# A change to a kernel

A Trainium2 kernel in raw Bass. Each change is traced through the code before it is run; then its result is given, and at the end why.

## The inputs

From the reference program:

~~~python
D_MODEL = 1024
BATCH = 1
SEQ = 512
DEPTH = 2
DEC_BATCH = 8
DEC_SEQ = 4
PAST_LEN = 4096
PAGE_SIZE = 128
N_MIXERS = 2
N_LRU = (DEPTH + 1) // 2
N_GDN = DEPTH // 2
CONV_W = 4
LRU_WIDTH = D_MODEL
LRU_BLOCKS = 4
LRU_BW = LRU_WIDTH // LRU_BLOCKS
LRU_C = 8.0
GDN_HEADS = 8
GDN_DK = 128
GDN_DV = 128
GDN_QK = GDN_HEADS * GDN_DK
GDN_VW = GDN_HEADS * GDN_DV
GDN_CONV_DIM = 2 * GDN_QK + GDN_VW
GDN_IN_DIM = GDN_CONV_DIM + GDN_VW + 2 * GDN_HEADS
GDN_CHUNK = 64
MEM_LEN = 256
XA_HEADS = 4
XA_HD = D_MODEL // XA_HEADS
D_FF = 3 * D_MODEL
N_EXPERTS = 8
TOP_K = 2
D_FF_EXPERT = D_FF // 2
DN_ALPHA = (2 * DEPTH) ** 0.25
DN_BETA = (8 * DEPTH) ** -0.25
LN_EPS = 1e-5
RMS_EPS = 1e-6
kernel_name = "hybrid_rglru_gdn_memxattn_decode_step"
~~~

The reference program's inputs, by name, type and shape:

~~~text
x_prompt: float32 [1, 512, 1024]
x_sample: float32 [8, 4, 1024]
mem_prompt: float32 [1, 256, 1024]
state_lru_h: float32 [1, 8, 1024]
state_lru_conv: float32 [1, 8, 3, 1024]
state_gdn_s: float32 [1, 8, 8, 128, 128]
state_gdn_conv: float32 [1, 8, 3, 3072]
cache_mem_k: float32 [2, 8, 256, 4, 256]
cache_mem_v: float32 [2, 8, 256, 4, 256]
ln_g: float32 [2, 3, 1024]
ln_b: float32 [2, 3, 1024]
xa_wq: float32 [2, 1024, 1024]
xa_wk: float32 [2, 1024, 1024]
xa_wv: float32 [2, 1024, 1024]
xa_wo: float32 [2, 1024, 1024]
lru_w_in: float32 [1, 1024, 2048]
lru_conv_w: float32 [1, 4, 1024]
lru_conv_b: float32 [1, 1024]
lru_gate_w: float32 [1, 4, 256, 512]
lru_gate_b: float32 [1, 4, 512]
lru_lambda: float32 [1, 1024]
lru_w_out: float32 [1, 1024, 1024]
gdn_w_in: float32 [1, 1024, 4112]
gdn_conv_w: float32 [1, 4, 3072]
gdn_a_log: float32 [1, 8]
gdn_dt_bias: float32 [1, 8]
gdn_norm_g: float32 [1, 128]
gdn_w_out: float32 [1, 1024, 1024]
ffn_w_gu: float32 [1, 1024, 6144]
ffn_w_down: float32 [1, 3072, 1024]
moe_router: float32 [1, 1024, 8]
moe_w_gu: float32 [1, 8, 1024, 3072]
moe_w_down: float32 [1, 8, 1536, 1024]
~~~

## The kernel

This version passes the check below. Parts that the changes do not touch are left out, as marked.

~~~python
import concourse.bass as bass
from concourse import mybir
from contextlib import ExitStack
P = 128
D, KT = 1024, 8
TP, NB, TS = 512, 8, 4
NS = NB * TS
T = TP + NS
HT = T // 2
CW, HIST = 4, 3
EXTP = HIST + TP
SEG = HIST + TS
# ... lines 13 to 16 left out
GH, C, NC = 8, 128, 4
NT = NC + 1
# ... lines 19 to 23 left out
CAPS = (208, 192, 168, 160, 144, 136, 128, 128)
CAP = max(CAPS)
CMAX = max(CAPS)
# ... lines 27 to 31 left out
EARLY = 3
# ... lines 33 to 41 left out
PICKED, GATHERED = 6, 2
# ... lines 43 to 57 left out
_TABS = [("ident", 128), ("ones", 128), ("mincl", 128), ("levels", LEVELS * 128), ("smincl", 32), ("smask", NB)]
# ... lines 59 to 82 left out
    start, before = chain.base + chain.k, chain.total
# ... lines 84 to 97 left out
def trunk(nc, I, O):
    F, R = mybir.dt.float32, mybir.dt.float32r
    ALU, ACT, AX = mybir.AluOpType, mybir.ActivationFunctionType, mybir.AxisListType
    MUL, ADD, SUB = ALU.mult, ALU.add, ALU.subtract
    ds = bass.ds
    with ExitStack() as ctx:
# ... lines 104 to 120 left out
        hl = sb("hl", [P, FT, T], R)
        WORK = 15200
        work = sb("work", [P, WORK])
        base_work = nc.sbuf_base - 4 * WORK
        lnsq = sb("lnsq", [P, 2, T])
        lnr = sb("lnr", [P, T])
        ps = ctx.enter_context(nc.psum_tensor("ps", [P, 8, 512], F))
        moe_x = nc.alloc_sbuf_tensor_at("moe_x", [P, 2 * KT * T], F, offset=at_x)
        moe_h = nc.alloc_sbuf_tensor_at("moe_h", [P, 2 * FT * T], F, offset=at_h)
        moe_wh = nc.alloc_sbuf_tensor_at("moe_wh", [P, SPLITS, KT, P], R, offset=at_x)
        moe_wl = nc.alloc_sbuf_tensor_at("moe_wl", [P, SPLITS, KT, P], R, offset=at_x + 4 * SPLITS * KT * P)
        rows_x = nc.dram_tensor("rows_x", (ROWS, D), F, kind="Internal").ap()
        rows_y = nc.dram_tensor("rows_y", (ROWS, D), F, kind="Internal").ap()
        def carve(arena=work, room=WORK):
            at = [0]
            def take(*shape):
                n = 1
                for s in shape:
                    n *= s
                v = arena[:, at[0]:at[0] + n]
                at[0] += n
                assert at[0] <= room, at[0]
                if len(shape) == 2:
                    v = v.rearrange("p (a b) -> p a b", b=shape[1])
                if len(shape) == 3:
                    v = v.rearrange("p (a b c) -> p a b c", b=shape[1], c=shape[2])
                return v
            return take
        def pc(name, a=0, b=None):
            lo, hi = PO[name]
            return par[:, lo + a:(hi if b is None else lo + b)]
        def tc(name, a=0, b=None):
            lo, hi = TO[name]
            return tab[:, lo + a:(hi if b is None else lo + b)]
        ident, ones = tc("ident"), tc("ones")
        def pair(i):
            return ps[:, 2 * i:2 * i + 2, 0:HT]
        def two(v):
            return v.rearrange("p (h c) -> p h c", h=2)
        w_in = [sem(f"w_in{j}") for j in range(RAW)]
        w_split = sem("w_split")
        w_used = sem("w_used")
        dve_chain, act_chain = sem("dve_chain"), sem("act_chain")
        pool_hi = sem("pool_hi")
        passed = sem("passed")
        ld_x, ld_par, ld_tab = sem("ld_x"), sem("ld_par"), sem("ld_tab")
        x_split_h, x_split_l = sem("x_split_h"), sem("x_split_l")
        out_done = sem("out_done")
        lru_gw_in = sem("lru_gw_in")
        lru_ext, lru_conv = sem("lru_ext"), sem("lru_conv")
        lru_gate_full, lru_gate_ev = sem("lru_gate_full"), sem("lru_gate_ev")
        lru_gelu, lru_act, lru_dve, lru_y, lru_yh = (sem("lru_gelu"), sem("lru_act"), sem("lru_dve"),
                                                     sem("lru_y"), sem("lru_yh"))
        lru_sp, lru_cst = sem("lru_sp"), sem("lru_cst")
        z_ready = sem("z_ready")
        z_sum, z_pw, z_acc, z_sq, z_var, z_mean = sem("z_sum"), sem("z_pw"), sem("z_acc"), sem("z_sq"), sem("z_var"), sem("z_mean")
        ln_sum, ln_d, ln_sq, ln_var, ln_std, ln_n, ln_x, ln_xh, ln_xl = (
            sem("ln_sum"), sem("ln_d"), sem("ln_sq"), sem("ln_var"), sem("ln_std"), sem("ln_n"),
            sem("ln_x"), sem("ln_xh"), sem("ln_xl"))
        mem_in, kv_ev = sem("mem_in"), sem("kv_ev")
        q_ev, c_in, c_used = sem("q_ev"), [sem(f"c_in{i}") for i in range(RING)], sem("c_used")
        ss_pe, ss_act, ss_dve = sem("ss_pe"), sem("ss_act"), sem("ss_dve")
        S_PROBT, S_OUTT = 1, 2
        S_EXP, S_SPREAD, S_OUT, S_HIGH = 1, 2, 3, 4
        S_QUERY, S_MAX, S_PROB, S_LOW = 1, 2, 3, 4
        pa_s, pa_max, pa_exp, pa_p, pa_tr, pa_pt, pa_o, pa_oh, pa_ol = (
            sem("pa_s"), sem("pa_max"), sem("pa_exp"), sem("pa_p"), sem("pa_tr"), sem("pa_pt"),
            sem("pa_o"), sem("pa_oh"), sem("pa_ol"))
        f_silu, f_h, f_hh, f_hl, f_y = sem("f_silu"), sem("f_h"), sem("f_hh"), sem("f_hl"), sem("f_y")
# ... lines 190 to 196 stand in the diff
        t_tr, t_h = sem("t_tr"), sem("t_h")
        m_sent, m_in, m_x, m_xe = sem("m_sent"), [sem("m_in0"), sem("m_in1")], sem("m_x"), sem("m_xe")
        m_wh, WH = lru_gate_full, 4 * BLK
        m_wl, WL = lru_gate_ev, 4 * BLK
        m_half, HALF = lru_act, 4 * BLK
        m_sum, SUM = lru_dve, 6 * BLK
        m_xl, XL = lru_ext, 2 * BLK
        m_hf, HF = lru_conv, 2 * BLK
        m_hp, HP0 = lru_gelu, 2 * BLK
        PER = FT + KT
        m_silu, m_h, m_yt, m_tr, m_ye, m_out = (sem("m_silu"), sem("m_h"), sem("m_yt"), sem("m_tr"),
                                                sem("m_ye"), sem("m_out"))
        c_in_y, c_stat, c_rstd, c_norm, c_tr, c_ev = ([sem(f"c_in_y{t}") for t in range(NT)], sem("c_stat"),
                                                      sem("c_rstd"), sem("c_norm"), sem("c_tr"), sem("c_ev"))
        act_chain2, dve_chain2 = sem("act_chain2"), sem("dve_chain2")
        b_pe = sem("b_pe")
        b_act, b_dve = sem("b_act"), sem("b_dve")
        BETA, RATE, GROWN = 1, 2, 3
        ARGUMENT, SUMS, ROWED, COLUMNS = 1, 2, 3, 5
        d_row, d_hist, d_s0, d_ext, d_z, d_conv, d_silu, d_cso = (
            sem("d_row"), sem("d_hist"), sem("d_s0"), sem("d_ext"), sem("d_z"), sem("d_conv"), sem("d_silu"),
            sem("d_cso"))
        d_tma = sem("d_tma")
        d_sq, d_ss, d_std, d_qk, d_tm, d_qg, d_egr = (sem("d_sq"), sem("d_ss"), sem("d_std"), sem("d_qk"),
                                                      sem("d_tm"), sem("d_qg"), sem("d_egr"))
        d_at, d_tt, d_uu, d_log = sem("d_at"), sem("d_tt"), sem("d_uu"), sem("d_log")
        d_kk, d_arg, d_dt, d_bl, d_pt, d_pte, d_ut, d_ute, d_wt, d_wte = (
            sem("d_kk"), sem("d_arg"), sem("d_dt"), sem("d_bl"), sem("d_pt"), sem("d_pte"),
            sem("d_ut"), sem("d_ute"), sem("d_wt"), sem("d_wte"))
        d_vn, d_vne, d_o, d_s, d_oe = sem("d_vn"), sem("d_vne"), sem("d_o"), sem("d_s"), sem("d_oe")
        d_svt, d_svte, d_svn, d_svne, d_so, d_sds, d_ssn, d_kdm = (
            sem("d_svt"), sem("d_svte"), sem("d_svn"), sem("d_svne"), sem("d_so"), sem("d_sds"), sem("d_ssn"),
            sem("d_kdm"))
        d_osq, d_oss, d_olog, d_ostd, d_on, d_yh, d_yl, d_sout = (
            sem("d_osq"), sem("d_oss"), sem("d_olog"), sem("d_ostd"), sem("d_on"), sem("d_yh"), sem("d_yl"), sem("d_sout"))
        W_LRU, W_LOUT = 0, 16
        W_KV0 = W_LOUT + 8
        W_Q0 = W_KV0 + 16
        W_FFN = W_Q0 + 16
        W_GDN = W_FFN + HALVES * 36
        W_GOUT = W_GDN + 4 * GH
        W_KV1 = W_GOUT + 8
        W_Q1 = W_KV1 + 16
        S_KV0 = [0, 4, 16, 28]
        S_LRU = [8, 12, 20, 24]
        S_LOUT = 32
        S_KV1 = [S_LOUT + 8, None, None, None]
        S_Q = [S_KV1[0] + 4, None]
        S_O = [S_Q[0] + 8, None]
        S_KV1[1] = S_O[0] + 8
        S_FFN = S_KV1[1] + 4
        S_KV1[2] = S_FFN + HALVES * 36
        S_GDN = S_KV1[2] + 4
        S_GOUT = S_GDN + 4 * GH
        S_KV1[3] = S_GOUT + 8
        S_Q[1] = S_KV1[3] + 4
        S_O[1] = S_Q[1] + 8
        S_MOE = S_O[1] + 8
        W_MOE = W_Q1 + 16
        assert S_MOE == W_MOE and W_MOE + NE * 36 == SLOTS
        def kv_at(l, t):
            if l == 0:
                return S_KV0[t // 4] + t % 4
            return S_KV1[t // 4] + t % 4
        def landed(l, i):
            per = (PAIRS - i % RING + RING - 1) // RING
            return per * l + i // RING + 1
        tk = carve(room=WORK - KT * MEM)
# ... lines 265 to 300 left out
        R_at = tk(2, NT)
# ... lines 302 to 304 left out
        M_half, M_sum, M_hf = tk(2, CMAX), tk(2, CMAX), tk(2, CMAX)
        tk(-(M_hf.offset - work[:, :].offset) % 8)
        M_x1 = tk(2 * KT * CMAX)
        M_hs = tk(2 * FT * CMAX)
        moe_x0 = nc.alloc_sbuf_tensor_at("moe_x0", [P, 2 * KT * CMAX], R, offset=base_x)
        moe_x1 = nc.alloc_sbuf_tensor_at("moe_x1", [P, 2 * KT * CMAX], R, offset=base_work + 4 * (M_x1.offset - work[:, :].offset))
        moe_hs = nc.alloc_sbuf_tensor_at("moe_hs", [P, 2 * FT * CMAX], R, offset=base_work + 4 * (M_hs.offset - work[:, :].offset))
        M_pick = M_hs[:, 0:NT * CMAX].rearrange("p (t c) -> p t c", c=CMAX)
        IOTA = flat(lnsq)[:, 6 * P:6 * P + CAP]
# ... lines 314 to 330 left out
        M_s, M_yt = tk(2, CMAX), tk(2, CMAX)
        tk = carve(moe_x, 2 * KT * T)
        Y_in = [(tk(D), tk(D)) for _ in range(NC)] + [(M_in[0][:, 0, :], M_in[0][:, 1, :])]
        tk = carve()
        G_eg, G_vb, G_dt, G_at = tk(2, T), [tk(NT, P) for _ in range(2)], [tk(NC, P) for _ in range(2)], [tk(NC, P) for _ in range(2)]
        G_u, G_bl, G_pt = [tk(NC, P) for _ in range(2)], tk(NC, P), tk(NC, P)
# ... lines 337 to 347 left out
        G_qkv = [tk(3, T) for _ in range(2)]
        G_z = [tk(T), tk(T), z2]
        tk = carve(moe_h[:, S0:S0 + 4 * T], 4 * T)
        G_kd, G_t, G_vn, G_svn = [tk(NT, P) for _ in range(2)], tk(NC, P), tk(2, P), tk(P)
        tk = carve(moe_h[:, S1:S1 + 4 * T], 4 * T)
        G_kb, G_masks = [tk(NT, P) for _ in range(2)], tk(LEVELS - 1, P)
# ... lines 354 to 361 left out
        B_r = [tk(T) for _ in range(10)]
        nc_block = ctx.enter_context(nc.Block())
        @nc_block.sync
        def _(sp):
# ... lines 366 to 383 left out
            sp.dma_start(x[:, :, :], I["xT"]).then_inc(ld_x, 16)
# ... lines 385 to 403 left out
            sp.wait_ge(r_dve, ORDER)
# ... lines 405 to 413 left out
            sp.wait_ge(r_dve, COUNTED)
# ... lines 415 to 429 left out
        def _(pool):
# ... lines 431 to 461 left out
            pool.wait_ge(r_dve, COUNTED)
# ... lines 463 to 465 left out
            with pool.Else():
                pool.wait_ge(zero_st, 16 * ZEROS)
                pool.wait_ge(r_dve, SLOTTED)
                for tt in range(NT):
                    n = P if tt < NC else NS
                    pool.wait_ge(t_h, NT + tt + 1)
# ... lines 472 to 520 left out
        def _(pe):
# ... lines 522 to 560 left out
            def lin_tile(*args, **more):
                for _ in lin_steps(*args, **more):
                    pass
            def linear(slot, direct, ah, al, freed, base, fresh=None, opened=False):
                if fresh is not None:
# ... lines 566 to 569 left out
                    for steps in pairs:
                        for _ in steps:
# ... lines 572 to 628 left out
            def attention(l):
# ... lines 630 to 660 left out
                for h in range(XH):
# ... lines 662 to 671 left out
                    for tt in range(4):
                        for mt in range(MT):
                            last = nc.tensor.transpose(ps[:, 6 + mt, tt * P:(tt + 1) * P], A_p[:, tt, mt * P:(mt + 1) * P], ident)
# ... lines 675 to 683 left out
                    elif h == 3:
                        pe.wait_ge(ss_act, 4 * l + S_OUT)
                        for dt in range(2):
                            last = nc.tensor.transpose(ps[:, 3, dt * P:(dt + 1) * P], A_so[:, dt * P:(dt + 1) * P], ident)
# ... lines 688 to 696 left out
                    if h == 1:
                        pe.wait_ge(ss_dve, 4 * l + S_PROB)
                        for mt in range(MT):
                            last = nc.tensor.transpose(ps[:, 3, mt * P:(mt + 1) * P], A_sp[:, mt * P:(mt + 1) * P], ident)
# ... lines 701 to 704 left out
            def experts(n, slot, direct, e0, first_ln):
                def one(e):
                    e36, e12, e8 = e * 36 + slot, (e + e0) * FT, (e + e0) * KT
                    def up(g):
                        opening = isinstance(g, int) and isinstance(e, int) and e == 0
                        if opening:
# ... lines 711 to 716 left out
                            for steps in pairs:
                                for _ in steps:
# ... lines 719 to 808 left out
            for _ in range(5):
# ... lines 810 to 817 left out
            for _ in first:
                pass
            pe.wait_ge(b_dve, ROWED)
            for tt in range(NT):
                n = P if tt < NC else NS
                for r in range(4):
                    last = nc.tensor.transpose(ps[0:n, 4, (tt * 4 + r) * GH:(tt * 4 + r + 1) * GH],
                                               B_r[r][0:GH, tt * P:tt * P + n], ident[0:GH, 0:GH])
# ... lines 826 to 835 left out
            def turn_kv(h):
# ... lines 837 to 839 left out
                for j in range(2):
                    for c in range(NC):
                        nc.tensor.transpose(ps[:, 2 + j, c * P:(c + 1) * P], G_qkv[h % 2][:, 1 + j, c * P:(c + 1) * P], ident)
                    last = nc.tensor.transpose(ps[0:NS, 7, j * P:(j + 1) * P], G_qkv[h % 2][:, 1 + j, TP:T], ident)
# ... lines 844 to 886 left out
            def head(h):
                following = project(h + 2) if h + 2 < GH else iter(())
                p = h % 2
                def fill(n):
                    for _ in range(n):
# ... lines 892 to 894 left out
                for c in range(NC):
                    nc.tensor.transpose(ps[:, 5, c * P:(c + 1) * P], G_bl[:, c, :], ident)
                nc.tensor.transpose(ps[0:NS, 7, 320:320 + NS], G_sbl[0:NS, :], ident[0:NS, 0:NS]).then_inc(d_pt, 1)
# ... lines 898 to 929 left out
                    fill((2, 1, 3, 0, 2, 0)[v - 1])
                    if v == 2 and h + 1 < GH:
                        lengths(h + 1, 1)
                pe.wait_ge(d_ute, h * LEVELS + LEVELS)
                for c in range(NC):
                    mm(ps[:, 4, c * P:(c + 1) * P], G_kb[p][:, c, :], G_u[p][:, c, :], start=True, stop=True)
                last = mm(ps[:, 5, 0:NS], G_kb[p][0:NS, NC, :], G_su[0:NS, p, :], start=True, stop=True)
                last.then_inc(d_wt, 1)
                fill(1)
                pe.wait_ge(d_wte, h + 1)
                pe.wait_ge(d_qg, h + 1)
                for c in range(NC):
                    if c:
                        pe.wait_ge(d_s, h * NC + c)
                    last = mm(ps[:, 6, c * P:(c + 1) * P], G_u[p][:, c, :], G_vb[p][:, c, :], start=True, stop=(c == 0))
                    if c:
                        last = mm(ps[:, 6, c * P:(c + 1) * P], G_wt[:, c, :], G_s[:, (c + 1) % 2, :], start=False, stop=True)
                    last.then_inc(d_vn, 1)
                    if c == 0:
                        sample_strips(h)
                    elif c == 1:
                        sample_v(h)
                    elif c == 2:
                        sample_out(h)
                    else:
                        sample_state(h)
                    fill(1)
                    pe.wait_ge(d_vne, h * NC + (c + 1))
                    last = mm(ps[:, 4, c * P:(c + 1) * P], G_kd[p][:, c, :], G_vn[:, c % 2, :], start=True, stop=True)
                    last.then_inc(d_o, 1)
                    if c == 0 and h + 1 < GH:
                        pe.wait_ge(d_at, h + 2)
                    last = mm(ps[:, 7, c * P:(c + 1) * P], G_vn[:, c % 2, :], G_at[p][:, c, :], start=True, stop=(c == 0))
                    if c:
                        last = mm(ps[:, 7, c * P:(c + 1) * P], G_s[:, (c + 1) % 2, :], G_qg[:, c * P:(c + 1) * P], start=False, stop=True)
                last.then_inc(d_so, 1)
                fill(100)
            following = project(1)
            def fill(n):
                for _ in range(n):
                    next(following, None)
            fill(8)
            lengths(0, 0)
            for v in range(1, LEVELS):
                last = nc.tensor.transpose(ps[:, 5 + v // 4, (v % 4) * P:(v % 4 + 1) * P], tc("levels", v * P, (v + 1) * P), ident)
            last.then_inc(b_pe, 1)
            fill(4)
            lengths(0, 1)
            fill(4)
            turn_kv(0)
            fill(8)
            gram(0)
            fill(100)
            for h in range(GH):
                head(h)
            out_length(GH - 1)
            pe.wait_ge(d_z, GH)
            opening(S_GOUT, 28, hh, hl, range(GH - 1), (d_yh, d_yl))
            linear(S_GOUT, 28, hh, hl, z_ready, KT * 2, opened=True)
            layer_norm(3)
            attention(1)
            layer_norm(4)
            def turn_tokens(lo, hi):
                for i in range(lo, hi):
                    hf, tt = divmod(i, NT)
                    w = P if tt < NC else NS
                    if i >= EARLY + 4:
                        pe.wait_ge(t_h, i - (EARLY + 4) + 1)
# ... lines 998 to 1003 stand in the diff
                    n = P if tt < NC else NS
                    last = mm(ps[0:n, tt, 0:NE], x[:, k, tt * P:tt * P + n], pc("router", 8 * k, 8 * k + 8),
                              start=(k == 0), stop=(k == KT - 1))
                if k == KT - 1:
                    last.then_inc(r_pe, 1)
                if k == 5:
                    pe.wait_ge(ln_n, KT * 4 + KT)
# ... lines 1011 to 1021 stand in the diff
                if r:
                    pe.wait_ge(m_ye, KT * (r - 1))
                for k in range(KT):
                    o = (k % 2) * CMAX
                    last = nc.tensor.transpose(ps[:, 4 + k // 2, o:o + P], M_in[r % 2][:, 0, k * P:(k + 1) * P], ident)
                    if c > P:
                        last = nc.tensor.transpose(ps[:, 4 + k // 2, o + c - P:o + c], M_in[r % 2][:, 1, k * P:(k + 1) * P], ident)
                last.then_inc(m_x, 1)
            def first_rows():
                pe.wait_ge(t_h, 2 * NT)
                for k in range(KT):
                    o = (k % 2) * CMAX
                    for tt in range(NT):
                        n = P if tt < NC else NS
                        if k == 0:
                            pe.wait_ge(r_dve, PICKED + tt + 1)
                        last = mm(ps[:, 4 + k // 2, o:o + CAPS[0]], T_x[0:n, tt, k * P:(k + 1) * P], M_pick[0:n, tt, 0:CAPS[0]],
                                  start=(tt == 0), stop=(tt == NT - 1))
                    if k % 2:
                        last.then_inc(r_pe, 1)
            def turn(r, d):
                c = CAPS[r]
                pe.wait_ge(m_yt, KT * r + d + 1)
                if d >= 2:
                    pe.wait_ge(m_ye, KT * r + d - 1)
                elif d == 0 and r + 1 < NE:
                    if r + 1 < WIDE:
                        pe.wait_ge(m_xl, XL + KT // 2 * (r + 2))
                    else:
                        pe.wait_ge(m_xe, KT // 2 * (r + 2))
                last = nc.tensor.transpose(ps[:, 4 + d % 2, 0:P], M_yt[:, d % 2, 0:P], ident)
                if c > P:
                    last = nc.tensor.transpose(ps[:, 4 + d % 2, P:2 * P], M_yt[:, d % 2, c - P:c], ident)
                last.then_inc(m_tr, 1)
            def turn_shares():
                pe.wait_ge(r_dve, SHARED + 1)
                pe.wait_ge(m_xe, KT // 2 * NE)
                for tt in range(NT):
                    n = P if tt < NC else NS
                    last = nc.tensor.transpose(ps[:, 6 + tt // NC, (tt % NC) * P:(tt % NC) * P + n], Z_share[0:n, tt, :], ident[0:n, 0:n])
                last.then_inc(r_pe, 1)
            def last_products(tt):
                n = P if tt < NC else NS
                for hf in range(2):
                    if tt >= 2:
                        pe.wait_ge(c_stat, tt - 1)
                    last = mm(ps[0:n, 4 + 2 * (tt % 2) + hf, :], Z_turned[:, tt * P:tt * P + n], M_y[:, 0, 512 * hf:512 * hf + 512],
                              start=True, stop=True)
                last.then_inc(r_pe, 1)
            def expert(r):
                c, e12, e36 = CAPS[r], r * FT, S_MOE + r * 36
                own, hid = rows_of(r), hidden_of(r)
                pe.wait_ge(m_xe, KT // 2 * (r + 1))
                for q in range(24):
                    slot, g, j = e36 + q, q // 4, q % 4
                    if j % 2 == 0:
                        ge(pe, m_h, (r - WIDE) * FT + g * 2 + (j // 2 - 1))
                    if r == WIDE and q in (0, 2):
                        pe.wait_ge(m_yt, KT * r - 3 + q // 2)
                    pe.wait_ge(w_in[slot % RAW], 16 * (slot // RAW + 1))
                    for k in range(KT):
                        last = mm(ps[:, j // 2, (j % 2) * c:(j % 2 + 1) * c], raw[:, slot % RAW, k, :], own[:, k, :],
                                  start=(k == 0), stop=(k == KT - 1))
                    last.then_inc(w_used, 1)
                    if q == 1 and r == WIDE:
                        turn(r - 1, KT - 2)
                    if q == 3 and r:
                        turn(r - 1, KT - 1)
# ... lines 1090 to 1107 left out
            def in_parts(bank, rel, k, moving, first, last_one):
                c = moving.shape[-1]
                mm(ps[:, bank, 0:2 * c], moe_wh[:, rel % SPLITS, k, :], moving.rearrange("p a c -> p (a c)"),
                   start=first, stop=False)
                return mm(ps[:, bank, 0:c], moe_wl[:, rel % SPLITS, k, :], moving[:, 0, :], start=False, stop=last_one)
# ... lines 1113 to 1148 left out
            pe.wait_ge(r_dve, COUNTED)
            over = pe.value_load(R_over[0:1, 0:1], min_val=0, max_val=1)
            with pe.If(over > 0):
                pe.wait_ge(r_dve, GATES)
                for tt in range(NC):
                    nc.tensor.transpose(ps[0:NE, 5, tt * P:(tt + 1) * P], R_gp[:, tt, :], ident)
                nc.tensor.transpose(ps[0:NE, 6, 0:NS], R_gp[0:NS, NC, :], ident[0:NS, 0:NS]).then_inc(r_pe, 1)
# ... lines 1156 to 1159 left out
            with pe.Else():
# ... lines 1161 to 1164 left out
                pe.wait_ge(r_dve, SHARED + 2)
# ... lines 1166 to 1168 left out
                for tt in range(NT):
# ... lines 1170 to 1173 left out
                    for hf in range(2):
# ... lines 1175 to 1177 left out
                        for k in range(4):
                            last = nc.tensor.transpose(ps[:, b, k * P:k * P + n], T_x[0:n, tt, (4 * hf + k) * P:(4 * hf + k + 1) * P],
                                                       ident[0:n, 0:n])
# ... lines 1181 to 1183 left out
        def _(act):
# ... lines 1185 to 1205 left out
            act.wait_ge(ld_x, 16)
# ... lines 1207 to 1576 left out
            act.dma_start(IOTA, I["places"]).then_inc(ld_x, 16)
            for i in range(2 * NT):
# ... lines 1579 to 1581 left out
                s(A(T_x[0:w, tt, 512 * hf:512 * hf + 512], ps[0:w, TBANK[i], :], ACT.Copy), t_h, i + 1)
            act.wait_ge(r_dve, DIFFERENCE)
            s(A(R_w[:, :, 0:1], R_w[:, :, 0:1], ACT.Exp), r_act, EXPONENT)
            def expert_rows(r):
# ... lines 1586 to 1589 left out
                for i in range(KT // 2):
                    if r == 0:
                        act.wait_ge(r_pe, GATHERED + i + 1)
                    s(A(own[:, 2 * i:2 * i + 2, 0, :] if r < WIDE else own[:, 2 * i:2 * i + 2, :],
                        ps[:, 4 + i, 0:2 * CMAX].rearrange("p (a b) -> p a b", b=CMAX)[:, :, 0:c], ACT.Copy),
# ... lines 1595 to 1648 left out
            act.wait_ge(r_dve, COUNTED)
# ... lines 1650 to 1703 left out
        def _(dve):
# ... lines 1705 to 1914 left out
            idb = ident.unsqueeze(1).to_broadcast((P, NC, P))
            b4 = lambda bank: ps[:, bank, :].rearrange("p (a b) -> p a b", b=P)
# ... lines 1917 to 1952 left out
            def first_level(h):
                s(V.tensor_tensor(G_sbl[0:NS, :], G_sdt[0:NS, h % 2, :], tc("levels", 0, NS)[0:NS, :], MUL))
                s(V.tensor_tensor(G_bl, G_dt[h % 2], tc("levels", 0, P).unsqueeze(1).to_broadcast((P, NC, P)), MUL), d_bl, h + 1)
                s(V.tensor_tensor(G_su[0:NS, h % 2, :], ident[0:NS, 0:NS], G_sbl[0:NS, :], SUB))
# ... lines 1957 to 1977 left out
            s(V.tensor_reduce(G_fold, ident.rearrange("p (a b) -> p b a", b=NS), AX.X, ADD))
# ... lines 1979 to 2019 left out
            def head(h):
# ... lines 2021 to 2024 left out
                s(V.tensor_tensor(G_st[0:NS, :], ident[0:NS, 0:NS], ps[0:NS, 7, 320:320 + NS], SUB))
# ... lines 2026 to 2070 left out
                for c in range(NC):
                    dve.wait_ge(d_o, h * NC + (c + 1))
                    if c:
                        s(V.scalar_tensor_tensor(G_s[:, c % 2, :], G_s[:, (c + 1) % 2, :], G_eg[:, p, c * P + P - 1:c * P + P],
                                                 ps[:, 4, c * P:(c + 1) * P], MUL, ADD), d_s, h * NC + (c + 1))
                    else:
                        s(V.tensor_copy(G_s[:, 0, :], ps[:, 4, 0:P]), d_s, h * NC + 1)
                    if c == 0:
                        s(V.tensor_tensor(G_kdm[0:NS, :, :], G_kd[p][0:NS, NC:NT, :].to_broadcast((NS, NB, P)),
                                          tc("smask")[0:NS, :].unsqueeze(2).to_broadcast((NS, NB, P)), MUL), d_kdm, h + 1)
                        if pro:
                            convolve(h + 2, 1, 0, 2)
                        if h:
                            out_low(h - 1)
                    if c == 1 and pro:
                        convolve(h + 2, 1, 2, CW)
                    if c == 2 and pro:
                        convolve(h + 2, 2, 0, 2)
                out_parts(h)
            for h in range(GH):
                head(h)
            out_state(GH - 1)
            out_norm(GH - 1)
            out_low(GH - 1)
            residual(S_GOUT, 3)
            layer_norm(3)
            attention(1)
            dve.wait_ge(w_used, S_O[1] + 1)
            for r in range(NE):
                s(V.memset(R_limit[:, r:r + 1], 8.0 * CAPS[r]))
                s(V.memset(R_base[:, r:r + 1], BASE[r] - 1.0))
            s(V.memset(R_l, 0.0))
            s(V.memset(R_sel, 0.0))
            s(V.memset(R_cum[:, 0, :], 0.0))
            s(V.memset(R_sl, 0.0))
            residual(S_O[1], 4)
            layer_norm(4)
            dve.wait_ge(r_pe, LOGITS)
            s(V.tensor_copy(R_l[:, 0:NC, :], ps[:, 0:NC, 0:NE]))
            s(V.tensor_copy(R_l[0:NS, NC, :], ps[0:NS, NC, 0:NE]), r_dve, LOADED)
            for tt in range(NT):
                s(V.max(R_m[:, tt, :], R_l[:, tt, :]))
                s(V.max_index(R_i[:, tt, :], R_m[:, tt, :], R_l[:, tt, :]))
            s(V.tensor_tensor(R_w[:, :, 0:1], R_m[:, :, 1:2], R_m[:, :, 0:1], SUB), r_dve, DIFFERENCE)
            s(V.tensor_copy(R_f, R_i))
            iob = pc("iota").unsqueeze(1).to_broadcast((P, NT, 8))
            for m, dst in ((0, R_g), (1, R_o)):
                s(V.tensor_tensor(dst, iob, R_f[:, :, m:m + 1].to_broadcast((P, NT, 8)), ALU.is_equal))
            s(V.tensor_tensor(R_sel[:, 0:NC, :], R_g[:, 0:NC, :], R_o[:, 0:NC, :], ADD))
            s(V.tensor_tensor(R_sel[0:NS, NC, :], R_g[0:NS, NC, :], R_o[0:NS, NC, :], ADD))
            s(V.tensor_copy(R_cum[:, 1, :], R_sel[:, 0, :]))
            for u in range(1, NT):
                s(V.tensor_tensor(R_cum[:, u + 1, :], R_cum[:, u, :], R_sel[:, u, :], ADD), *((r_dve, CHOSEN) if u == NT - 1 else ()))
            dve.wait_ge(r_pe, RANKS)
            s(V.scalar_tensor_tensor(R_key, ps[:, 4, NT * 8:(NT + 1) * 8], 8.0, pc("iota"), MUL, SUB))
            s(V.max(R_km, R_key))
            s(V.max_index(R_ki, R_km, R_key), r_dve, ORDER)
            s(V.tensor_tensor(R_ov, R_km, R_limit, ALU.is_gt))
            s(V.tensor_reduce(R_over, R_ov, AX.X, ALU.max), r_dve, COUNTED)
            s(V.tensor_copy(R_kf, R_ki))
            s(V.tensor_tensor(R_perm, R_kf.unsqueeze(1).to_broadcast((P, NE, 8)),
                              pc("iota").unsqueeze(2).to_broadcast((P, NE, 8)), ALU.is_equal))
            s(V.tensor_tensor(R_pb, R_perm, R_base.unsqueeze(1).to_broadcast((P, NE, 8)), MUL))
            s(V.tensor_reduce(R_start, R_pb, AX.X, ADD))
            s(V.tensor_tensor(R_sl[:, 0:NC, :], ps[:, 4, 0:NC * 8].rearrange("p (a b) -> p a b", b=8),
                              R_start.unsqueeze(1).to_broadcast((P, NC, 8)), ADD))
            s(V.tensor_tensor(R_sl[0:NS, NC, :], ps[0:NS, 4, NC * 8:NT * 8], R_start[0:NS, :], ADD))
            for m, src in ((0, R_g), (1, R_o)):
# ... lines 2139 to 2144 stand in the diff
            s(V.tensor_tensor(R_w[:, :, 0:1], R_w[:, :, 0:1], R_w[:, :, 1:2], MUL))
            def combine(tt):
                n = P if tt < NC else NS
                z = T_x[0:n, tt, :]
                dve.wait_ge(c_in_y[tt], 32)
                for m in range(2):
                    s(V.scalar_tensor_tensor(z, Y_in[tt][m][0:n, :], Z_w[0:n, m, tt:tt + 1], z, MUL, ADD))
            def shares():
                rw = R_w.rearrange("p t m -> p m t")
                for m in range(2):
                    s(V.tensor_scalar(Z_at[:, m, :], R_at[:, m, :], float(BASE[NE - 1]), None, SUB))
                    s(V.tensor_scalar(Z_wl[:, m, :], Z_at[:, m, :], 0.0, None, ALU.is_ge))
                    s(V.tensor_tensor(Z_wl[:, m, :], Z_wl[:, m, :], rw[:, 1 - m, :], MUL))
                    s(V.tensor_tensor(Z_w[:, m, :], rw[:, 1 - m, :], Z_wl[:, m, :], SUB))
                    s(V.tensor_scalar(R_tmp.rearrange("p a b -> p (a b)")[:, m * NT:(m + 1) * NT], R_at[:, m, :], BASE[NE - 1] - 1.0, None, ALU.min))
                s(V.tensor_copy(Z_slot, R_tmp.rearrange("p a b -> p (a b)")[:, 0:2 * NT].rearrange("p (m t) -> p m t", m=2)))
                for tt in range(NT):
                    n = P if tt < NC else NS
                    for m, dst in ((0, Z_share[0:n, tt, :]), (1, Z_tmp[0:n, :])):
                        s(V.tensor_scalar(dst, IOTA[0:n, 0:P], Z_at[0:n, m, tt:tt + 1], Z_wl[0:n, m, tt:tt + 1], ALU.is_equal, MUL))
                    s(V.tensor_tensor(Z_share[0:n, tt, :], Z_share[0:n, tt, :], Z_tmp[0:n, :], ADD),
                      *((r_dve, SHARED + 1) if tt == NT - 1 else ()))
            def turned(r, d):
                n = 2 if CAPS[r] > P else 1
                dve.wait_ge(m_tr, r * KT + d + 1)
                if d == 0 and r:
                    dve.wait_ge(m_out, OUT_BY[r - 1])
                s(V.tensor_copy(M_y[:, 0:n, d * P:(d + 1) * P], ps[:, 4 + d % 2, 0:n * P].rearrange("p (a b) -> p a b", b=P)),
                  m_ye, r * KT + d + 1)
            def expert(r):
                c, e12, own = CAPS[r], r * FT, hidden_of(r)
                for f in range(FT):
                    dve.wait_ge(m_silu, e12 + f + 1)
                    s(V.tensor_tensor(own[:, f, :], M_s[:, f % 2, 0:c], ps[:, f % 2, c:2 * c], MUL), m_h, e12 - WIDE * FT + f + 1)
                    if f == 0 and r == WIDE:
                        turned(r - 1, KT - 2)
                    if f == 1 and r:
                        turned(r - 1, KT - 1)
                    if r == NE - 1 and f == 4:
                        dve.wait_ge(r_pe, SHARED_T + 1)
                        s(V.tensor_copy(Z_turned[:, 0:TP], ps[:, 6, :]))
                        s(V.tensor_copy(Z_turned[:, TP:T], ps[:, 7, 0:NS]), r_dve, SHARED + 2)
                    if r == NE - 1 and f >= FT - NT:
                        combine(f - (FT - NT))
                for d in range(KT - 1):
                    turned(r, d)
            def low_weights(n):
                if n < WIDE * 36:
                    slot = S_MOE + n
                    dve.wait_ge(m_wh, WH + n + 1)
                    s(V.tensor_tensor(moe_wl[:, n % SPLITS], raw[:, slot % RAW], moe_wh[:, n % SPLITS].bitcast(F), SUB), m_wl, WL + n + 1)
            def low_rows(r):
                if r < WIDE:
                    c, own = CAPS[r], rows_of(r)
                    for i in range(KT // 2):
                        dve.wait_ge(m_xe, KT // 2 * r + i + 1)
                        s(V.tensor_tensor(own[:, 2 * i:2 * i + 2, 1, :],
                                          ps[:, 4 + i, 0:2 * CMAX].rearrange("p (a b) -> p a b", b=CMAX)[:, :, 0:c],
                                          own[:, 2 * i:2 * i + 2, 0, :].bitcast(F), SUB), m_xl, XL + KT // 2 * r + i + 1)
            def wide_expert(r):
                c, e12, base = CAPS[r], r * FT, r * 36
                own = hidden_of(r)
                for f in range(FT):
                    n = 2 * f + 1
                    dve.wait_ge(m_half, HALF + r * PER + f + 1)
                    if f:
                        dve.wait_ge(m_silu, e12 + f)
                    s(V.tensor_tensor(M_sum[:, :, 0:c], ps[:, 2 * (f % 2):2 * (f % 2) + 2, 0:c], M_half[:, :, 0:c], ADD), m_sum, SUM + e12 + f + 1)
                    if f < FT - 1:
                        low_weights(base + n - 1 + SPLITS)
                    dve.wait_ge(m_silu, e12 + f + 1)
                    if f >= 2:
                        dve.wait_ge(m_hp, HP0 + 2 * (e12 + f - 1))
                    s(V.tensor_tensor(M_hf[:, f % 2, 0:c], M_s[:, f % 2, 0:c], M_sum[:, 1, 0:c], MUL), m_hf, HF + e12 + f + 1)
                    if f in (0, 2) and r:
                        turned(r - 1, KT - 2 + f // 2)
                    if f < FT - 1:
                        low_weights(base + n + SPLITS)
                f = FT - 1
                dve.wait_ge(m_hp, HP0 + 2 * (e12 + f) + 1)
                s(V.tensor_tensor(own[:, f, 1, :], M_hf[:, f % 2, 0:c], own[:, f, 0, :].bitcast(F), SUB), m_hp, HP0 + 2 * (e12 + f + 1))
                low_weights(base + 22 + SPLITS)
                low_weights(base + 23 + SPLITS)
                if r + 1 < NE:
                    low_rows(r + 1)
                d = 0
                for n in range(24, 36):
                    if d < KT and n + 1 == 24 + ((d + 1) * FT + KT - 1) // KT:
                        dve.wait_ge(m_half, HALF + r * PER + FT + d + 1)
                        if d >= 2:
                            dve.wait_ge(m_tr, r * KT + d - 1)
                        elif r:
                            dve.wait_ge(m_tr, (r - 1) * KT + KT - 1 + d)
                        s(V.tensor_tensor(M_yt[:, d % 2, 0:c], ps[:, d % 4, 0:c], M_half[:, d % 2, 0:c], ADD), m_yt, r * KT + d + 1)
                        if d >= 2:
                            turned(r, d - 2)
                        d += 1
                    low_weights(base + n + SPLITS)
            over = dve.value_load(R_over[0:1, 0:1], min_val=0, max_val=1)
            with dve.If(over > 0):
                for k in range(KT):
                    dve.wait_ge(ln_xh, KT * (NLN - 2) + k + 1)
                    split_low(xl[:, k, :], x[:, k, :], xh[:, k, :], ln_xl, KT * (NLN - 2) + k + 1)
                for m, dst in ((0, R_g), (1, R_o)):
                    s(V.tensor_tensor(dst, dst, R_w[:, :, 1 - m:2 - m].to_broadcast((P, NT, NE)), MUL))
                s(V.tensor_tensor(R_g, R_g, R_o, ADD))
                for tt in range(NT):
                    s(V.tensor_tensor(R_mix[:, tt, :].rearrange("p (r e) -> p r e", e=NE),
                                      R_perm.rearrange("p e r -> p r e"),
                                      R_g[:, tt, :].unsqueeze(1).to_broadcast((P, NE, NE)), MUL))
                s(V.tensor_reduce(R_gp, R_mix.rearrange("p t (r e) -> p t r e", e=NE), AX.X, ADD), r_dve, GATES)
                dve.wait_ge(r_pe, TURNED)
                s(V.tensor_copy(R_row[0:NE, 0:TP], ps[0:NE, 5, :]), r_row, 1)
                s(V.tensor_copy(R_row[0:NE, TP:T], ps[0:NE, 6, 0:NS]), r_row, 2)
                experts(NE, S_MOE, HALVES, True, 5)
# ... lines 2260 to 2272 stand in the diff
                shares()
                for r in range(NE):
                    (wide_expert if r < WIDE else expert)(r)
                    if r == WIDE:
                        dve.wait_ge(m_sent, 16 * 2 * NT)
                        for tt in range(NT):
                            n = P if tt < NC else NS
                            s(V.tensor_scalar(T_x[0:n, tt, :], T_x[0:n, tt, :], ALPHA, None, MUL))
                turned(NE - 1, KT - 1)
                def statistics(tt):
                    n = P if tt < NC else NS
                    dve.wait_ge(r_pe, SHARED_T + tt + 2)
                    z = T_x[0:n, tt, :].rearrange("p (a b) -> p a b", b=512)
                    s(V.tensor_tensor(z, z, ps[0:n, 4 + 2 * (tt % 2):6 + 2 * (tt % 2), :], ADD))
                    for i in range(2):
                        s(V.bn_stats(C_st[0:n, tt, 6 * i:6 * i + 6], T_x[0:n, tt, 512 * i:512 * i + 512]))
                    s(V.bn_aggr(C_mv[0:n, tt, :], C_st[0:n, tt, :]), c_stat, tt + 1)
                def normalise(tt):
                    n = P if tt < NC else NS
                    dve.wait_ge(c_rstd, tt + 1)
                    s(V.tensor_scalar(T_x[0:n, tt, :], T_x[0:n, tt, :], C_mv[0:n, tt, 0:1], C_rs[0:n, tt, :], SUB, MUL),
                      c_norm, tt + 1)
                def half_columns(tt):
                    n = P if tt < NC else NS
                    dve.wait_ge(c_tr, 2 * tt + 2)
                    for i in range(4):
                        k = 4 + i
                        s(V.tensor_scalar(x[:, k, tt * P:tt * P + n], ps[:, 2 * (tt % 2) + 1, i * P:i * P + n],
                                          pc("lng", 40 + k, 41 + k), pc("lnb", 40 + k, 41 + k), MUL, ADD),
                          *((m_sum, SUM + WIDE * FT + tt - NC + 2) if i == 3 else ()))
                statistics(0)
                for tt in range(NT):
                    if tt + 1 < NC:
                        statistics(tt + 1)
                    normalise(tt)
                    if tt + 1 == NC:
                        statistics(NC)
                half_columns(NC - 1)
                half_columns(NC)
            dve.end_ifs()
N_OUT = 2 + 2 * NL + 2 + NT
def kernel(**inputs):
    import numpy as np
    import concourse.bacc as bacc
    from concourse.bass_utils import run_bass_kernel_spmd as run
    g = {k: np.asarray(v) for k, v in inputs.items()}
    def feat(a):
        a = a.reshape(-1, a.shape[-1])
        return np.ascontiguousarray(a.reshape(a.shape[0], -1, P).transpose(2, 1, 0))
    def slots(w):
        n = w.shape[1] // P
        return w.reshape(KT, P, n, P).transpose(2, 1, 0, 3).reshape(n, P, KT * P)
    def hidden(gu, down):
        f = gu.shape[1] // 2
        a = np.stack([slots(gu[:, :f]), slots(gu[:, f:])], 1).reshape(-1, P, KT * P)
        t = down.reshape(FT, P, KT, P).transpose(2, 0, 1, 3).reshape(12, KT, P, P)
        return [a, t.transpose(0, 2, 1, 3).reshape(12, P, KT * P)]
    win = slots(g["lru_w_in"][0])
    order = [win[[8 + 2 * b, 9 + 2 * b, 2 * b, 2 * b + 1]] for b in range(BLK)]
    order.append(slots(g["lru_w_out"][0]))
    order += [slots(g[n][0]) for n in ("xa_wk", "xa_wv", "xa_wq", "xa_wo")]
    gu, dn = g["ffn_w_gu"][0], g["ffn_w_down"][0]
    for i in range(HALVES):
        c = slice(i * FF, (i + 1) * FF)
        order += hidden(np.concatenate([gu[:, :2 * FF][:, c], gu[:, 2 * FF:][:, c]], 1), dn[c])
    gin = g["gdn_w_in"][0]
    gs = slots(gin[:, :4096])
    order.append(gs.reshape(4, GH, P, KT * P).transpose(1, 0, 2, 3).reshape(4 * GH, P, KT * P))
    order.append(slots(g["gdn_w_out"][0]))
# ... lines 2342 to 2368 left out
    tab[:, TO["ident"][0]:TO["ident"][1]] = i == j
    tab[:, TO["ones"][0]:TO["ones"][1]] = 1.0
    tab[:, TO["mincl"][0]:TO["mincl"][1]] = np.where(i >= j, 0.0, NEG)
    for v in range(LEVELS):
        w = 1 << v
        tab[:, TO["levels"][0] + v * P:TO["levels"][0] + (v + 1) * P] = \
# ... lines 2375 to 2396 left out
    I = {k: nc.dram_tensor(k, v.shape, f32, kind="ExternalInput").ap() for k, v in ins.items()}
# ... lines 2398 to 2413 left out
~~~

## The check

Each version is built for the chip and then run in the instruction-level simulator with its race detector on. The run must end, and the outputs must be finite and agree with the reference within bounds. A version can fail by a data race, a semaphore race, a deadlock, NaN or inf, wrong values, a read of memory that it has not written, or a refusal by the build. The simulator fills memory that was never written with NaN and refuses most reads of bytes that still belong to an earlier tile.

## Change 1, to the kernel above

~~~diff
--- before.py
+++ after.py
@@ -190,7 +190,7 @@
         r_pe, r_act, r_dve = sem("r_pe"), sem("r_act"), sem("r_dve")
         LOGITS, RANKS, TURNED = 1, 2, 3
         TRIANGLE, EXPONENT = 1, 2
-        LOADED, DIFFERENCE, CHOSEN, ORDER, COUNTED, SLOTTED, GATES = 1, 2, 3, 4, 5, 6, 7
+        LOADED, DIFFERENCE, CHOSEN, ORDER, COUNTED, SLOTTED, GATES = 1, 2, 3, 4, 5, 6, PICKED + NT + 1
         r_row, g_in = sem("r_row"), sem("g_in")
         row_st = sem("row_st")
         zeroed, zero_st = sem("zeroed"), sem("zero_st")
@@ -998,6 +998,10 @@
                     for k in range(4):
                         last = nc.tensor.transpose(ps[0:w, TBANK[i], k * P:(k + 1) * P], x[:, 4 * hf + k, tt * P:tt * P + w], ident)
                     last.then_inc(t_tr, 1)
+            def keep_warm(n, bank):
+                for _ in range(n):
+                    mm(ps[:, bank, :], ident, tc("levels", 0, 4 * P), start=True, stop=True)
+            keep_warm(5, 7)
             for k in range(KT):
                 pe.wait_ge(ln_x, KT * 4 + k + 1)
                 for tt in range(NT):
@@ -1011,11 +1015,14 @@
                     turn_tokens(0, EARLY)
             pe.wait_ge(r_dve, LOADED)
             turn_tokens(EARLY, EARLY + 4)
+            keep_warm(4, 4)
             pe.wait_ge(r_act, TRIANGLE)
             pe.wait_ge(r_dve, CHOSEN)
             mm(ps[:, 4, 0:(NT + 1) * 8], M_tri, R_sel.rearrange("p a b -> p (a b)"), start=True, stop=False)
             mm(ps[:, 4, 0:(NT + 1) * 8], ones, R_cum.rearrange("p a b -> p (a b)"), start=False, stop=True).then_inc(r_pe, 1)
             turn_tokens(EARLY + 4, 2 * NT)
+            pe.wait_ge(t_h, EARLY + 1)
+            keep_warm(4, 0)
             def expert_rows(r):
                 c = CAPS[r]
                 pe.wait_ge(m_in[r % 2], IN_BY[r])
@@ -2139,6 +2146,13 @@
                 s(V.tensor_tensor(R_tmp, R_sl, src, MUL))
                 s(V.tensor_reduce(R_at[:, m, :], R_tmp, AX.X, ADD))
             s(V.tensor_copy(R_slot, R_at), r_dve, SLOTTED)
+            dve.wait_ge(ld_x, 32)
+            for tt in range(NT):
+                n = P if tt < NC else NS
+                pick = M_pick[0:n, tt, :]
+                s(V.tensor_scalar(pick, IOTA[0:n, 0:CMAX], R_at[0:n, 0, tt:tt + 1], None, ALU.is_equal))
+                s(V.scalar_tensor_tensor(pick, IOTA[0:n, 0:CMAX], R_at[0:n, 1, tt:tt + 1], pick, ALU.is_equal, ADD),
+                  r_dve, PICKED + tt + 1)
             dve.wait_ge(r_act, EXPONENT)
             s(V.tensor_scalar(R_w[:, :, 1:2], R_w[:, :, 0:1], 1.0, None, ADD))
             s(V.reciprocal(R_w[:, :, 1:2], R_w[:, :, 1:2]))
@@ -2260,13 +2274,6 @@
                 last_norm(5)
             with dve.Else():
                 s = Serial(dve, dve_chain2)
-                dve.wait_ge(ld_x, 32)
-                for tt in range(NT):
-                    n = P if tt < NC else NS
-                    pick = M_pick[0:n, tt, :]
-                    s(V.tensor_scalar(pick, IOTA[0:n, 0:CMAX], R_at[0:n, 0, tt:tt + 1], None, ALU.is_equal))
-                    s(V.scalar_tensor_tensor(pick, IOTA[0:n, 0:CMAX], R_at[0:n, 1, tt:tt + 1], pick, ALU.is_equal, ADD),
-                      r_dve, PICKED + tt + 1)
                 for n in range(SPLITS):
                     low_weights(n)
                 low_rows(0)
~~~

### Trace

**Step 1, the hunks.**
- Hunk 1 changes `GATES` from 7 to `PICKED + NT + 1` = 6 + 5 + 1 = 12 on `r_dve`.
- Hunk 2 adds `keep_warm(n, bank)` and calls `keep_warm(5, 7)`: five matmuls over all 512 columns of PSUM bank 7, before the router loop. Operands are `ident` and four level masks.
- Hunk 3 adds `keep_warm(4, 4)` on bank 4 after the `LOADED` wait, then a wait `t_h >= 4` and `keep_warm(4, 0)` on bank 0.
- Hunk 4 moves the `M_pick` construction and `dve.wait_ge(ld_x, 32)` ahead of the branch on VectorE.
- Hunk 5 removes the same lines from the Else arm.

**Step 2, does `r_dve` still count correctly?** The common path gives LOADED 1, DIFFERENCE 2, CHOSEN 3, ORDER 4, COUNTED 5, SLOTTED 6. The loop then gives 7 for tt=0, 9 for tt=2 and 11 for tt=4. In the If arm the `R_gp` reduce is the next increment, number 12, which equals the new `GATES`. In the Else arm the next increment is `SHARED + 1`. The increments before it are the same eleven as before, so an unchanged `SHARED` still fits. TensorE waits on `GATES` only inside its If arm, so a 12 from the other arm cannot satisfy it. The count closes.

**Step 3, can the moved `ld_x` wait hang?** `act.dma_start(IOTA, I["places"]).then_inc(ld_x, 16)` stands at the outer level, before ScalarE's `T_x` loop and before its `COUNTED` wait. It runs on either arm. With the 16 from `x`, the total is 32. The printed ScalarE lines around it wait on nothing VectorE makes after SLOTTED; the lines just before it are left out. TensorE's `first_rows` wants 7 through 11, which now arrive earlier. No cycle appears in the printed lines.

**Step 4, are the moved operands ready, and does the moved write damage anything?** `R_at` is complete before SLOTTED on the same Serial chain. `IOTA` is complete at 32. `M_pick` covers 5*208 = 1040 columns of `M_hs`. Between its new and old places VectorE only finishes `R_w`, and the Else arm wrote `M_pick` while `R_w`, `R_at` and `R_l` were around. Attention and layer norm 4 are over by the time logits exist. In the If arm `R_mix` and `R_gp` are written later on the same engine. The addresses in the If arm's other buffers are in left-out lines. `R_w` is not touched by the pick operations, and `shares` still reads it after several chained operations of the second Serial. Nothing printed breaks.

**Step 5, is `keep_warm` itself a legal matmul?** `tc("levels", 0, 4 * P)` is 512 columns. The code transposes masks at `5 + v // 4` and subscripts `levels` per v, in a chunk of C = 128, so seven masks fit and 512 columns are inside the table. The output is one bank of 512 fp32, the limit. `ident` serves as the stationary operand, 128 by 128. The table was loaded long before. Legal.

**Step 6, bank 4: is anything live there?** Logits for tt=4 sit in bank 4. `R_l[0:NS, NC, :]` is copied before `LOADED`, which TensorE waits for. `keep_warm(4, 4)` follows, then the rank matmul with `start=True` clears the bits of the bank and overwrites. The same engine writes PSUM in issue order, as the Trainium skill's PSUM page states. VectorE reads bank 4 only after `RANKS`. Safe.

**Step 7, bank 0: is anything live there?** `turn_tokens` waits `t_h >= i - 6` from i = 7, so seven banks rotate. During the router loop banks 0 to 4 hold open logits and a transpose clears a bank's bits, so `TBANK[0..2]` can only be from 5, 6, 7. The next four go to banks freed by `LOADED` other than 4, which receives ranks. That leaves 0 to 3, and `t_h >= 4` matches i = 3 in bank 0. The table itself is in left-out lines. Items 7 to 9 wait on t_h 1 to 3, matching reuse of the first three banks. Bank 0 is then free, and the wait cannot hang since i = 3 was transposed long before.

**Step 8, bank 7: who still uses it when the first `keep_warm` runs?** TensorE reaches `keep_warm(5, 7)` directly after `layer_norm(4)` and `turn_tokens`' definitions. No printed wait stands between. The first wait, `ln_x >= 33`, comes after the five matmuls. So at this point ScalarE and VectorE are still deriving the normalised x from statistics that TensorE put in PSUM.

**Step 9, which banks hold those statistics?** The body of `layer_norm` is left out, but a printed wait constrains it. At k = 5 the router stops at `pe.wait_ge(ln_n, KT * 4 + KT)`, that is 40, all eight strips of norm 4, just before `turn_tokens(0, EARLY)`. Those transposes have i = 0, 1, 2, so hf = 0, and read only x strips 0 to 3. These are already covered by `ln_x >= 38` at k = 5. TensorE writes only PSUM, so the wait on `ln_n` can guard only the target banks, which step 7 places in 5, 6 and 7.

**Step 10, which of these is it?** A value T = 544 wide needs two banks, and `pair(i)` takes banks 2i and 2i+1. If pair 2 (4 and 5) were read until `ln_n` 40, the tt = 4 logit matmul into bank 4 at k = 0 would already conflict, because it waits only for one `ln_x`. Pair 3, banks 6 and 7, is the fit: it is untouched until that `ln_n` wait. So bank 7 appears to be read by the norm up to `ln_n` 40.

**Step 11, what follows.** `keep_warm(5, 7)` writes bank 7 while those reads are pending. Its `start=True` overwrites columns 0 to 511, including the 272 of the second half of the tokens. No semaphore orders this write after ScalarE's or VectorE's reads. The PSUM page warns that TensorE writing a bank and quadrant that another engine reads is a collision, with wrong data. The race detector would meet an unordered write and read. The remaining doubt is whether an unseen wait closes the end of `layer_norm` on TensorE.

**Step 12, weighing.** The moved picks, the new `GATES` and banks 4 and 0 hold. The exposed place is bank 7, where the printed `ln_n` guard comes after the new write. The forecast is a data race there, with wrong values behind it. The pass case would rest on left-out norm lines that drain bank 7 first.

Verdict before the run: it fails with a data race (chance of passing: 36 in 100).

### Result

The version failed with a data race.

~~~text
PsumBankConflict: PSUM bank conflict (core 0): Activation READ(ps) and the earlier PE WRITE(ps) both use PSUM bank 7, partitions 0-31, and nothing orders them: the earlier instruction is PE instruction #10235 and engine Activation is only synchronized with PE instructions through #10228.
Prior Instruction I-16212 :  PE Matmult out=[dt.float32@ps_set+3584:[[4096, 128], [1, 512]]] in=[dt.float32@tab_set+384:[[1320, 128], [1, 512]], dt.float32@tab_set:[[1320, 128], [1, 128]]] start_tensor_calc=True stop_tensor_calc=True tile_size=(128, 128) tile_position=(0, 0) 
Current Instruction I-24788 : ACT Activation wait:S[ln_sum]>=5 out=[dt.float32@lnsq_set:[[1088, 128], [1, 544]]] in=[dt.float32@ps_set+3072:[[4096, 128], [512, 2], [1, 272]], 0, 0.03125, 0] func=ActivationFunctionType.Square  update:S[z_mean]++1
~~~

## Trying a fix

Steps 8 to 11 found it: `keep_warm(5, 7)` is PE #10235 at ps+3584, bank 7. ScalarE's Square reads banks 6 and 7 from ps+3072 after `ln_sum` 5, synchronized with PE only through #10228. The warm matmuls need a drained bank; bank 0 after `ln_x` 33 supplies one.

~~~diff
--- before.py
+++ after.py
@@ -1002,5 +1002,6 @@
                 for _ in range(n):
                     mm(ps[:, bank, :], ident, tc("levels", 0, 4 * P), start=True, stop=True)
-            keep_warm(5, 7)
+            pe.wait_ge(ln_x, KT * 4 + 1)
+            keep_warm(5, 0)
             for k in range(KT):
                 pe.wait_ge(ln_x, KT * 4 + k + 1)
~~~

The passing kernel already writes logits to bank 0, all 128 partitions, after `ln_x` 33, so five warm matmuls there meet no new reader. The logit group's `start` then overwrites its columns. The added wait is the loop's own first wait, so no count changes and no deadlock arises. Remaining risks are faults the first one hid: `TBANK` for the later warm-up of bank 0, and what the earlier `M_pick` overlaps. Chance of passing: 84 in 100.

The patched version passed the check.

The run confirms, in the simulator and not on a chip, that warm-up in bank 0 after `ln_x` 33 passes. "`keep_warm(5, 7)` is PE #10235" is too wide: the call makes five matmuls, of which that is one. The patch cures the fault but adds more order than the message asks: bank 0 lies outside the Square's read. Whether some other access to bank 0 needs the added wait rests on left-out lines. The overlap of these five matmuls with the norm before its first finished strip is given up. No other printed place needs mending.

## Why change 1 failed

The deciding rule comes from the message, and the PSUM page of the Trainium skill states the same collision: a TensorE write and another engine's read of one bank and quadrant need an order between them. Before the change, the `ln_n` 40 wait stood ahead of `turn_tokens(0, EARLY)`, and no printed TensorE write reached bank 7 between the norm and that wait.

A chip would be harmed: the matmul may overwrite sums not yet read, or collide with the read. This was not run on a chip.

The trace in hindsight. The forecast of a data race was right; the wrong values behind it were not shown, since the check stopped at the race. Steps 8 and 9 decided it: no printed wait between `layer_norm(4)` and the warm-up, and `ln_n` 40 as the guard of the norm's banks.

Step 10 was an inference from left-out norm lines; the message confirms that banks 6 and 7 are read there, though not that reading lasts until `ln_n` 40. Step 5 inferred seven masks; the printed row of 1320 confirms it, 384 + 7 * 128 + 32 + 8. Step 7's `TBANK` order remains a guess.

The pass agrees, for the simulator only, with the outcome of steps 2 to 7: the picks, `GATES`, `keep_warm(4, 4)` and `keep_warm(4, 0)` stay in the patched version. `GATES` is waited for only in the If arm, and whether that arm ran is not shown.

To carry over. When dummy matmuls are added to keep TensorE busy, find which other engine still reads or writes the chosen PSUM bank at that point and which wait orders that access before the matmul's write; a later guard such as the `ln_n` wait can reveal the bank in use.
